# A change to a kernel

A Trainium2 kernel in Tile. Each change is traced through the code before it is run; then its result is given, and at the end why.

## The reference

~~~python
import jax, jax.numpy as jnp
from jax import lax
import numpy as np
D_MODEL = 2048
BATCH = 1
SEQ = 512
DEPTH = 2
DEC_BATCH = 8
DEC_SEQ = 16
PAST_LEN = 256
CHUNK = 64
N_A = DEPTH // 2
N_B = DEPTH - N_A
EXPAND_A = 2
E_A = EXPAND_A * D_MODEL
POOL_WINDOWS = (2, 4, 8, 16)
N_POOL_GROUPS = len(POOL_WINDOWS)
G_A = E_A // N_POOL_GROUPS
POOL_PAD = max(POOL_WINDOWS) - 1
N_HEADS = 16
HEAD_DIM = D_MODEL // N_HEADS
W_B = N_HEADS * HEAD_DIM
Q_BLOCK = 128
EPS = 1e-6
F_BIAS_MEAN = 3.0
kernel_name = 'yoco_pool_fox_streaming_step'
def rmsnorm(x, g):
    xf = x.astype(jnp.float32)
    r = lax.rsqrt(jnp.mean(xf * xf, axis=-1, keepdims=True) + EPS)
    return (xf * r).astype(x.dtype) * g
def pool_mix(u, prev, pos0, w_grp, scale):
    B, T, _ = u.shape
    full = jnp.concatenate([prev.astype(u.dtype), u], axis=1)
    cs = jnp.cumsum(full.astype(jnp.float32), axis=1)
    cs = jnp.pad(cs, ((0, 0), (1, 0), (0, 0)))
    end = cs[:, POOL_PAD + 1:]
    uf = u.astype(jnp.float32)
    pos = pos0 + jnp.arange(T)
    outs = []
    for g, w in enumerate(POOL_WINDOWS):
        sl = slice(g * G_A, (g + 1) * G_A)
        start = lax.slice_in_dim(cs, POOL_PAD + 1 - w, POOL_PAD + 1 - w + T, axis=1)[..., sl]
        cnt = jnp.minimum(pos + 1, w).astype(jnp.float32)
        d = (end[..., sl] - start) / cnt[None, :, None] - uf[..., sl]
        outs.append(jnp.einsum('btc,cd->btd', d, w_grp[g].astype(jnp.float32)))
    y = jnp.concatenate(outs, axis=-1) * scale.astype(jnp.float32)
    return y.astype(u.dtype), full[:, -POOL_PAD:]
def fox_attention(q, k, v, Fq, Fk, q_pos, k_pos):
    B, T, H, Dh = q.shape
    scale = HEAD_DIM ** -0.5
    Fk_t = jnp.transpose(Fk, (0, 2, 1))
    def block(args):
        qb, Fqb, pb = args
        s = jnp.einsum('bqhd,bkhd->bhqk', qb, k, preferred_element_type=jnp.float32) * scale
        s = s + jnp.transpose(Fqb, (0, 2, 1))[..., None] - Fk_t[:, :, None, :]
        mask = k_pos[None, :] <= pb[:, None]
        s = jnp.where(mask[None, None], s, -jnp.inf)
        p = jax.nn.softmax(s, axis=-1)
        o = jnp.einsum('bhqk,bkhd->bqhd', p.astype(v.dtype), v, preferred_element_type=jnp.float32)
        return o.astype(q.dtype)
    if T > Q_BLOCK and T % Q_BLOCK == 0:
        nb = T // Q_BLOCK
        qb = jnp.moveaxis(q.reshape(B, nb, Q_BLOCK, H, Dh), 1, 0)
        Fqb = jnp.moveaxis(Fq.reshape(B, nb, Q_BLOCK, H), 1, 0)
        pb = q_pos.reshape(nb, Q_BLOCK)
        o = lax.map(block, (qb, Fqb, pb))
        return jnp.moveaxis(o, 0, 1).reshape(B, T, H, Dh)
    return block((q, Fq, q_pos))
def trunk(x, pos0, pool_prev, past_k, past_v, past_logf, norm_a, w_in_a, w_grp_a, scale_a, w_out_a,
          norm_kv, w_kv, b_f, norm_b, w_in_b, w_out_b, norm_f):
    B, T, _ = x.shape
    new_pool = []
    for l in range(N_A):
        h = rmsnorm(x, norm_a[l])
        z = h @ w_in_a[l]
        u, gate = z[..., :E_A], z[..., E_A:]
        y, st = pool_mix(u, pool_prev[l], pos0, w_grp_a[l], scale_a[l])
        x = x + (y * jax.nn.silu(gate)) @ w_out_a[l]
        new_pool.append(st)
    hk = rmsnorm(x, norm_kv)
    kvf = hk @ w_kv
    k = kvf[..., :W_B].reshape(B, T, N_HEADS, HEAD_DIM)
    v = kvf[..., W_B:2 * W_B].reshape(B, T, N_HEADS, HEAD_DIM)
    logf = jax.nn.log_sigmoid(kvf[..., 2 * W_B:].astype(jnp.float32) + b_f.astype(jnp.float32))
    if past_k is None:
        k_all, v_all, logf_all = k, v, logf
    else:
        k_all = jnp.concatenate([past_k.astype(k.dtype), k], axis=1)
        v_all = jnp.concatenate([past_v.astype(v.dtype), v], axis=1)
        logf_all = jnp.concatenate([past_logf.astype(jnp.float32), logf], axis=1)
    F_all = jnp.cumsum(logf_all, axis=1)
    P = k_all.shape[1] - T
    q_pos = pos0 + jnp.arange(T)
    k_pos = jnp.arange(P + T)
    Fq = F_all[:, P:]
    for l in range(N_B):
        h = rmsnorm(x, norm_b[l])
        z = h @ w_in_b[l]
        q = z[..., :W_B].reshape(B, T, N_HEADS, HEAD_DIM)
        gate = z[..., W_B:]
        o = fox_attention(q, k_all, v_all, Fq, F_all, q_pos, k_pos).reshape(B, T, W_B)
        x = x + (o * jax.nn.silu(gate)) @ w_out_b[l]
    return rmsnorm(x, norm_f), k, v, logf, jnp.stack(new_pool)
def setup_inputs(seed: int = 0) -> dict:
    key = jax.random.key(seed)
    ks = jax.random.split(key, 20)
    f32 = jnp.float32
    nrm = lambda k, s: jax.random.normal(k, s, f32)
    return {
        'x_prompt': nrm(ks[0], (BATCH, SEQ, D_MODEL)),
        'x_sample': nrm(ks[1], (DEC_BATCH, DEC_SEQ, D_MODEL)),
        'cache_k': nrm(ks[2], (DEC_BATCH, PAST_LEN, N_HEADS, HEAD_DIM)),
        'cache_v': nrm(ks[3], (DEC_BATCH, PAST_LEN, N_HEADS, HEAD_DIM)),
        'cache_logf': jax.nn.log_sigmoid(F_BIAS_MEAN + nrm(ks[4], (DEC_BATCH, PAST_LEN, N_HEADS))),
        'state_pool': nrm(ks[5], (N_A, DEC_BATCH, POOL_PAD, E_A)),
        'norm_a': 1.0 + 0.02 * nrm(ks[6], (N_A, D_MODEL)),
        'w_in_a': nrm(ks[7], (N_A, D_MODEL, 2 * E_A)) * D_MODEL ** -0.5,
        'w_grp_a': nrm(ks[8], (N_A, N_POOL_GROUPS, G_A, G_A)) * G_A ** -0.5,
        'scale_a': 1.0 + 0.02 * nrm(ks[9], (N_A, E_A)),
        'w_out_a': nrm(ks[10], (N_A, E_A, D_MODEL)) * E_A ** -0.5,
        'norm_kv': 1.0 + 0.02 * nrm(ks[11], (D_MODEL,)),
        'w_kv': nrm(ks[12], (D_MODEL, 2 * W_B + N_HEADS)) * D_MODEL ** -0.5,
        'b_f': F_BIAS_MEAN + 0.1 * nrm(ks[13], (N_HEADS,)),
        'norm_b': 1.0 + 0.02 * nrm(ks[14], (N_B, D_MODEL)),
        'w_in_b': nrm(ks[15], (N_B, D_MODEL, 2 * W_B)) * D_MODEL ** -0.5,
        'w_out_b': nrm(ks[16], (N_B, W_B, D_MODEL)) * W_B ** -0.5,
        'norm_f': 1.0 + 0.02 * nrm(ks[17], (D_MODEL,)),
    }
def reference(x_prompt, x_sample, cache_k, cache_v, cache_logf, state_pool, norm_a, w_in_a, w_grp_a,
              scale_a, w_out_a, norm_kv, w_kv, b_f, norm_b, w_in_b, w_out_b, norm_f):
    pool_zero = jnp.zeros((N_A, x_prompt.shape[0], POOL_PAD, E_A), x_prompt.dtype)
    y_prompt, k_prompt, v_prompt, logf_prompt, pool_prompt = trunk(
        x_prompt, 0, pool_zero, None, None, None, norm_a, w_in_a, w_grp_a, scale_a, w_out_a,
        norm_kv, w_kv, b_f, norm_b, w_in_b, w_out_b, norm_f)
    y_sample, k_sample, v_sample, logf_sample, pool_sample = trunk(
        x_sample, cache_k.shape[1], state_pool, cache_k, cache_v, cache_logf, norm_a, w_in_a, w_grp_a,
        scale_a, w_out_a, norm_kv, w_kv, b_f, norm_b, w_in_b, w_out_b, norm_f)
    return (y_prompt, y_sample, k_prompt, v_prompt, logf_prompt, pool_prompt,
            k_sample, v_sample, logf_sample, pool_sample)
_drawn_inputs = setup_inputs
def setup_inputs(seed=0):
    import zlib
    import numpy as np
    out = dict(_drawn_inputs(seed))
    spreads = {}
    factors = {'cache_logf': 8.6,
     'norm_a': 2.772,
     'scale_a': 5.918,
     'norm_kv': 2.903,
     'norm_b': 8.0,
     'norm_f': 7.971}
    for name, (base, spread) in spreads.items():
        noise = np.random.default_rng([zlib.crc32(name.encode()), seed]).standard_normal(out[name].shape)
        drawn = base * np.exp(spread * noise) if base else spread * noise
        out[name] = __import__('jax').numpy.asarray(drawn.astype(out[name].dtype))
    for name, factor in factors.items():
        out[name] = (out[name] * factor).astype(out[name].dtype)
    return out
~~~

## The kernel

This version passes the check below. Parts that the changes do not touch are left out, as marked.

~~~python
import numpy as np
from contextlib import ExitStack
import concourse.bass as bass
import concourse.tile as tile
from concourse import mybir
from concourse._compat import with_exitstack
from concourse.masks import make_identity
F32 = mybir.dt.float32
F32R = mybir.dt.float32r
AF = mybir.ActivationFunctionType
ALU = mybir.AluOpType
AX = mybir.AxisListType
PSUM = bass.MemoryType.PSUM
DRAM = bass.MemoryType.DRAM
P = 128
D = 2048
KT = D // P
NP = 512
NB = 8
NI = 16
NS = NB * NI
NT = NP + NS
TT = NT // P
HALF = NT // 2
E_A = 4096
G_A = 1024
PAST = 256
H = 16
# ... lines 29 to 32 left out
UW = PAD + NP + NB * SEG
@with_exitstack
def tile_yoco_step(ctx, tc, i, o):
    nc = tc.nc
    dma = nc.sync.dma_start
    store = nc.sync.dma_start
    const = ctx.enter_context(tc.tile_pool(name="const", bufs=1))
    big = ctx.enter_context(tc.tile_pool(name="big", bufs=1))
    wp = ctx.enter_context(tc.tile_pool(name="wp", bufs=1))
    dram = ctx.enter_context(tc.tile_pool(name="dram", bufs=1, space=DRAM))
    def csel(t, view, pattern, op, fill, base, cm):
        nc.gpsimd.affine_select(out=view, in_=view, pattern=pattern, compare_op=op, fill=fill, base=base,
                                channel_multiplier=cm)
    def newton_rsqrt(pool, v, r, shape, tag):
        a = pool.tile(shape, F32, tag=tag, name=tag)
        nc.scalar.activation(a, v, AF.Sqrt)
        nc.vector.reciprocal(r, a)
        nc.vector.tensor_tensor(a, r, r, op=ALU.mult)
        nc.vector.tensor_tensor(a, a, v, op=ALU.mult)
        nc.vector.tensor_scalar(a, a, -0.5, 1.5, op0=ALU.mult, op1=ALU.add)
        nc.vector.tensor_tensor(r, r, a, op=ALU.mult)
    ident = const.tile([P, P], F32, name="ident")
    make_identity(nc, ident)
    ones = const.tile([P, P], F32, name="ones")
    nc.vector.memset(ones, 1.0)
# ... lines 58 to 65 stand in the diff
        nc.scalar.activation(hi, x, AF.Copy)
        nc.vector.tensor_tensor(lo, x, hi.bitcast(F32), op=ALU.subtract)
    def wchunk(src, nk, nn, scale=None):
        raw = wp.tile([P, nk, nn], F32, tag="raw", name="raw", bufs=4)
        dma(raw, src)
        if scale is not None:
            nc.vector.tensor_tensor(raw, raw, scale.unsqueeze(2).to_broadcast([P, nk, nn]), op=ALU.mult)
        hi = wp.tile([P, nk, nn], F32R, tag="whi", name="whi", bufs=3)
        lo = wp.tile([P, nk, nn], F32R, tag="wlo", name="wlo", bufs=3)
# ... lines 75 to 82 left out
    def tbank():
        return ps.tile([P, 512], F32, tag="t", name="tb", bufs=2)
    def transpose(out, x, n=P):
        nc.tensor.transpose(out, x, ident[:n, :n])
    win = i["w_in_a"][0].rearrange("(kt p) n -> p kt n", p=P)
    wkv = i["w_kv"].rearrange("(kt p) n -> p kt n", p=P)
# ... lines 89 to 91 left out
    xh = big.tile([P, KT, NT], F32R, tag="xh", name="xh")
    xl = big.tile([P, KT, NT], F32R, tag="xl", name="xl")
    acc = big.tile([P, KT, NT], F32, tag="acc", name="acc")
    with tc.tile_pool(name="pa", bufs=1) as pa, tc.tile_pool(name="psa", bufs=1, space=PSUM) as psa:
        count = [0]
        def psmm():
            count[0] += 1
# ... lines 99 to 124 stand in the diff
                transpose(tp[:, j, :], x[:, 4, j * P : (j + 1) * P])
            nc.vector.tensor_copy(acc[:, ks, NP:], tp)
            xg = pa.tile([P, 2, P], F32, tag="tmp", name="xg")
            nc.vector.tensor_tensor(xg, tp, na_c[:, ks].unsqueeze(2).to_broadcast([P, 2, P]), op=ALU.mult)
            split(xh[:, ks, NP:], xl[:, ks, NP:], xg)
            for j in range(2):
                k = 2 * e + j
                tp = tbank()
                for t in range(4):
                    transpose(tp[:, t * P : (t + 1) * P], x[:, t, j * P : (j + 1) * P])
                nc.scalar.activation(xh[:, k, :NP], tp, AF.Copy, scale=na_c[:, k : k + 1])
# ... lines 136 to 152 stand in the diff
                pr = tbank()
                nc.tensor.matmul(pr[:, :P], ones, dg, start=True, stop=True)
                nc.vector.tensor_copy(R[:, t * P : (t + 1) * P], pr[:, :P])
        def gemm_pair(src, nkt, xs, hook=None):
            pp = [psmm(), psmm()]
            for c in range(nkt // 2):
                if hook is not None:
                    hook(c)
                wh, wl = wchunk(src[:, 2 * c : 2 * c + 2, :], 2, 2 * P)
                for b in range(2):
                    for k in range(2):
                        kk = 2 * c + k
                        xhi, xlo = xs(kk)
                        mm3(pp[b], wh[:, k, b * P : (b + 1) * P], wl[:, k, b * P : (b + 1) * P], xhi, xlo, kk == 0,
                            kk == nkt - 1)
            return pp
        def xs(k):
            return xh[:, k, :], xl[:, k, :]
        def u_pair(g, p, last, hook=None):
            c0 = g * G_A + p * 2 * P
            w = 2 << g
            pp = gemm_pair(win[:, :, c0 : c0 + 2 * P], KT, xs, hook)
# ... lines 175 to 177 left out
            for b in range(2):
                ub = pa.tile([P, UW], F32, tag="ub", name="ub")
# ... lines 180 to 219 left out
        def gate_pair(g, p):
            c0 = E_A + g * G_A + p * 2 * P
            pp = gemm_pair(win[:, :, c0 : c0 + 2 * P], KT, xs)
            sg = pa.tile([P, 2, NT], F32, tag="sg", name="sg")
# ... lines 224 to 227 left out
        def y_pair(g, p, sg):
            wg = i["w_grp_a"][0, g].rearrange("(kt p) n -> p kt n", p=P)
            pp = gemm_pair(wg[:, :, p * 2 * P : (p + 1) * 2 * P], 8, lambda k: (d8[0][:, k, :], d8[1][:, k, :]))
            mh = pa.tile([P, 2, NT], F32R, tag="mh", name="mh", bufs=2)
            ml = pa.tile([P, 2, NT], F32R, tag="ml", name="ml", bufs=2)
            for b in range(2):
                t = sg[:, b, :]
                e = g * 8 + p * 2 + b
                nc.vector.scalar_tensor_tensor(halves(t), pp[b][:, :, :HALF], sc_c[:, e : e + 1], halves(t), op0=ALU.mult,
                                               op1=ALU.mult)
                split(mh[:, b, :], ml[:, b, :], t)
            return mh, ml
        def out_pairs(g, p, m, after=None):
            k0 = g * 8 + p * 2
            for c in range(8):
                pp = gemm_pair(wout[:, k0 : k0 + 4, c * 2 * P : (c + 1) * 2 * P], 4,
                               lambda k: (m[k // 2][0][:, k % 2, :], m[k // 2][1][:, k % 2, :]))
                for b in range(2):
                    a = halves(acc[:, 2 * c + b, :])
                    nc.vector.tensor_tensor(a, pp[b][:, :, :HALF], a, op=ALU.add)
                    if after is not None:
                        after(2 * c + b)
# ... lines 250 to 259 stand in the diff
        for g in range(4):
            last = pa.tile([P, 8, PAD], F32, tag="pp", name="last")
            for p in range(4):
                u_pair(g, p, last, start if g + p == 0 else None)
                if pend is not None:
                    out_pairs(*pend)
                    pend = None
            m = []
            for p in range(4):
                sg = gate_pair(g, p)
# ... lines 270 to 272 left out
                m.append(y_pair(g, p, sg))
            pend = (g, 2, m)
        xh = big.tile([P, KT, NT], F32R, tag="xh", name="xh2")
        xl = big.tile([P, KT, NT], F32R, tag="xl", name="xl2")
        sq = pa.tile([P, NT], F32, tag="s0", name="sq")
        def after(k):
            split(xh[:, k, :], xl[:, k, :], acc[:, k, :])
            s = pa.tile([P, NT], F32, tag="tmp", name="sqk")
# ... lines 281 to 287 left out
        v = pa.tile([P, NT], F32, tag="ub", name="v2")
        for s in range(2):
            pr = tbank()
# ... lines 291 to 293 left out
    xres = dram.tile([P, TT, D], F32, name="xres")
    with ExitStack() as ctx2:
        pb = ctx2.enter_context(tc.tile_pool(name="pb", bufs=1))
# ... lines 297 to 300 left out
        scC = dram.tile([P, PAST], F32, name="scC")
        scN = dram.tile([H, NS], F32, name="scN")
        work = []
        def tick():
            while work:
                try:
                    next(work[0])
                    return
                except StopIteration:
                    work.pop(0)
        def proj(src, c0, scale, also=None):
            pp = ps.tile([P, 2, 512], F32, tag="mm", name="mmb", bufs=2)
# ... lines 313 to 322 left out
        def natural(t, n, p_out, s_out, h):
# ... lines 324 to 330 left out
            nc.scalar.activation(n[:, 4, :], b[:, :P], AF.Copy)
            store(p_out[0, :, h, :].rearrange("(t p) d -> p t d", p=P), n[:, :4, :])
            store(s_out[:, :, h, :].rearrange("b s d -> (b s) d"), n[:, 4, :])
        def k_block(h):
            pp = proj(wkv, h * P, nkv_c)
            kt = pb.tile([P, NT], F32, tag="kt", name="kt", bufs=2)
            nc.vector.tensor_tensor(halves(kt), pp[:, :, :HALF], halves(R), op=ALU.mult)
            kh = pb.tile([P, NP], F32R, tag="kh", name="kh")
            kl = pb.tile([P, NP], F32R, tag="kl", name="kl")
            split(kh, kl, kt[:, :NP])
            return kt, kh, kl
        def v_block(h, kt):
            kn = pb.tile([P, TT, P], F32, tag="kn", name="kn")
            pp = proj(wkv, D + h * P, nkv_c, natural(kt, kn, o["k_prompt"], o["k_sample"], h))
            vt = pb.tile([P, NT], F32, tag="vt", name="vt")
            nc.vector.tensor_tensor(halves(vt), pp[:, :, :HALF], halves(R), op=ALU.mult)
            return vt
        def v_rows(h, vt, v):
            vn = pb.tile([P, TT, P], F32, tag="vn", name="vn")
            yield from natural(vt, vn, o["v_prompt"], o["v_sample"], h)
            vh = pb.tile([P, 3, P], F32R, tag="vh", name="vh")
# ... lines 352 to 364 stand in the diff
                for n in range(2):
                    nc.tensor.matmul(pl[32 * q : 32 * q + 32, n, :HALF], wr[:, k, :], acc[:, k, n * HALF : (n + 1) * HALF],
                                     start=(k < 4), stop=(k >= 12))
            lt = pi.tile([P, NT], F32, name="lt")
            nc.vector.tensor_tensor(halves(lt), pl[:, :, :HALF], halves(R), op=ALU.mult)
            sel = pi.tile([P, H], F32, name="sel")
# ... lines 371 to 376 stand in the diff
            bf = pi.tile([P, H], F32, name="bf")
            dma(bf, i["b_f"].partition_broadcast(P))
            NZ = TT * H
            z = pi.tile([P, NZ], F32, name="z")
            nc.vector.tensor_tensor(z.rearrange("p (t h) -> p t h", h=H), pz[:, :NZ].rearrange("p (t h) -> p t h", h=H),
                                    bf.unsqueeze(1).to_broadcast([P, TT, H]), op=ALU.add)
            e = pi.tile([P, NZ], F32, name="e")
# ... lines 384 to 386 left out
            dn = pi.tile([P, NZ], F32, name="dn")
            nc.vector.tensor_scalar_add(dn, e, 2.0)
            nc.vector.reciprocal(dn, dn)
            nc.vector.tensor_tensor(e, e, dn, op=ALU.mult)
            q2 = pi.tile([P, NZ], F32, name="q2")
            nc.vector.tensor_tensor(q2, e, e, op=ALU.mult)
            nc.vector.tensor_scalar_mul(dn, q2, 1.0 / 15)
            for c in (13, 11, 9, 7, 5, 3):
                nc.vector.scalar_tensor_tensor(dn, dn, 1.0 / c, q2, op0=ALU.add, op1=ALU.mult)
            nc.vector.scalar_tensor_tensor(dn, dn, 1.0, e, op0=ALU.add, op1=ALU.mult)
            nc.vector.tensor_scalar_min(z, z, 0.0)
            lf = pi.tile([P, TT, H], F32, name="lf")
# ... lines 399 to 421 stand in the diff
            nc.tensor.matmul(pf[:, 64:128], ones, lfp, start=True, stop=True)
            car = pi.tile([P, 4, H], F32, name="car")
            nc.vector.tensor_copy(car, pf[:, 64:128].rearrange("p (t h) -> p t h", h=H))
            nc.vector.tensor_copy(Fq, pf[:, :64].rearrange("p (t h) -> p t h", h=H))
            for t in range(1, 4):
# ... lines 427 to 462 stand in the diff
                                 stop=True)
            transpose(pq[:H, 2 * P : 3 * P], fn)
            nc.vector.tensor_copy(FqS, pq[:, : 2 * H].rearrange("p (g h) -> p g h", h=H))
# ... lines 466 to 479 stand in the diff
        csel(cm, cm, [[-1, P]], ALU.is_ge, NEG, 0, 1)
        sm = pk.tile([P, 2, NB, NI], F32, name="sm")
        nc.gpsimd.memset(sm, 0.0)
        for g in range(2):
            csel(sm, sm[:, g], [[-32, NB], [-1, NI]], ALU.is_ge, NEG, 128 * g, 1)
            csel(sm, sm[:, g], [[32, NB], [0, NI]], ALU.is_ge, NEG, 31 - 128 * g, -1)
        smf = sm.rearrange("p g b s -> p g (b s)")
# ... lines 487 to 493 stand in the diff
            pp = proj(winb, h * P, nb_c, also)
            sc = float(P) ** -0.5
            nc.vector.scalar_tensor_tensor(qt[:, :HALF], pp[:, 0, :HALF], sc, R[:, :HALF], op0=ALU.mult, op1=ALU.mult)
            nc.vector.scalar_tensor_tensor(qt[:, HALF:], pp[:, 1, : NP - HALF], sc, R[:, HALF:NP], op0=ALU.mult,
                                           op1=ALU.mult)
            nc.vector.scalar_tensor_tensor(qs[:, :, :NI], pp[:, 1, NP - HALF : HALF].rearrange("p (b s) -> p b s", s=NI), sc,
                                           R[:, NP:].rearrange("p (b s) -> p b s", s=NI), op0=ALU.mult, op1=ALU.mult)
            qh = pk.tile([P, NP], F32R, tag="qh", name="qh")
            ql = pk.tile([P, NP], F32R, tag="ql", name="ql")
            split(qh, ql, qt)
            return qt, qh, ql, qs.rearrange("p b s -> p (b s)")
        def gate_block(h, also=None):
            sg = pb.tile([P, NT], F32, tag="vt", name="sgb")
            pp = proj(winb, D + h * P, nb_c, also)
            nc.vector.tensor_tensor(halves(sg), pp[:, :, :HALF], halves(R), op=ALU.mult)
            nc.scalar.activation(sg, sg, AF.Silu)
            if h == H - 1:
# ... lines 511 to 517 stand in the diff
            for q in range(4):
                dma(fs[32 * q : 32 * q + 32, :, :PAST],
# ... lines 520 to 528 stand in the diff
            return vc
        def attn(h, kt, kh, kl, v, q_, fk, fs, kc, vc):
            def turn_keys(kct, g, b):
                a = tbank()
                for j in range(4):
                    transpose(a[:, j * P : (j + 1) * P], kc[:, 8 * g + 4 * b + j, :])
                dst = kct[:, b * 512 : (b + 1) * 512]
                if b % 2:
                    nc.scalar.activation(dst, a, AF.Copy)
                else:
                    nc.vector.tensor_copy(dst, a)
            def running(kct, g):
                sp = psb.tile([P, 512], F32, tag="s", name="sp", bufs=2)
                for q in range(4):
                    b = 4 * g + q
                    nc.tensor.matmul(sp[32 * q : 32 * q + 32, :PAST], qsf[:, 32 * b : 32 * b + 32],
                                     kct[:, q * PAST : (q + 1) * PAST], start=True, stop=True)
                nc.tensor.matmul(sp[:, PAST : PAST + NS], qsf[:, P * g : P * (g + 1)], kt[:, NP:NT], start=True, stop=True)
                nc.vector.scalar_tensor_tensor(s2[:, g, :], sp[:, : PAST + NS], FqS[:, g, h : h + 1], fs[:, g, :],
                                               op0=ALU.add, op1=ALU.subtract)
            def new(t):
# ... lines 550 to 558 left out
                s = pr[t]
                nc.vector.scalar_tensor_tensor(s, sp[:, :kw], Fq[:, t, h : h + 1], fk[:, :kw], op0=ALU.add,
                                               op1=ALU.subtract)
                nc.vector.tensor_tensor(s[:, ts], s[:, ts], cm, op=ALU.add)
                mx = pk.tile([P, 1], F32, tag="mx", name="mx", bufs=2)
                nc.vector.tensor_reduce(mx, s, axis=AX.X, op=ALU.max, negate=True)
                rw = pk.tile([P, 1], F32, tag="rw", name="rw", bufs=2)
                nc.scalar.activation(s, s, AF.Exp, bias=mx, accum_out=rw)
                nc.vector.reciprocal(rw, rw)
                nc.vector.tensor_scalar_mul(s, s, rw)
            def turn_new(t):
                kw = (t + 1) * P
                ts = slice(t * P, kw)
                a = tbank()
                for j in range(t + 1):
                    transpose(a[:, j * P : (j + 1) * P], pr[t][:, j * P : (j + 1) * P])
                n = min(t + 1, 3)
                av = a[:, : n * P].rearrange("p (j q) -> p j q", q=P)
                nc.scalar.activation(pth[:, :n, ts], av, AF.Copy)
                nc.vector.tensor_tensor(ptl[:, :n, ts], av, pth[:, :n, ts].bitcast(F32), op=ALU.subtract)
                if t == 3:
# ... lines 580 to 593 stand in the diff
            kct = pk.tile([P, NB * P], F32, tag="kct", name="kct")
            turn_keys(kct, 1, 0)
            yield
            turn_keys(kct, 1, 1)
            yield
            new(1)
            yield
            running(kct, 1)
            nc.vector.tensor_tensor(s2[:, :, PAST:], s2[:, :, PAST:], smf, op=ALU.add)
            mx = pk.tile([P, 2], F32, tag="mx2", name="mx2", bufs=2)
            nc.vector.tensor_reduce(mx, s2, axis=AX.X, op=ALU.max, negate=True)
            rw = pk.tile([P, 2], F32, tag="rw2", name="rw2", bufs=2)
            for g in range(2):
                nc.scalar.activation(s2[:, g, :], s2[:, g, :], AF.Exp, bias=mx[:, g : g + 1], accum_out=rw[:, g : g + 1])
            nc.vector.reciprocal(rw, rw)
            for g in range(2):
                nc.vector.tensor_scalar_mul(s2[:, g, :], s2[:, g, :], rw[:, g : g + 1])
            yield
            new(2)
# ... lines 613 to 625 stand in the diff
                    transpose(a[:, j * P : (j + 1) * P], s2[:, g, j * P : (j + 1) * P])
                nc.scalar.activation(pts[:, g].rearrange("p j n -> p (j n)"), a[:, : 3 * P], AF.Copy)
                yield
            turn_new(2)
            yield
            turn_new(3)
            yield
            vn, vh, vl = v
            po = psb.tile([P, 512], F32, tag="s", name="po", bufs=2)
            for g in range(2):
                for q in range(4):
                    for kb in range(2):
                        nc.tensor.matmul(po[32 * q : 32 * q + 32, g * P : (g + 1) * P], pts[:, g, kb, 32 * q : 32 * q + 32],
                                         vc[:, 2 * (4 * g + q) + kb, :], start=(kb == 0), stop=False)
# ... lines 640 to 646 stand in the diff
            for j in range(3):
                js = slice(j * P, NP)
                nc.tensor.matmul(op[:, js], vh[:, j, :], pth[:, j, js], start=(j == 0), stop=False)
                nc.tensor.matmul(op[:, js], vh[:, j, :], ptl[:, j, js], start=False, stop=False)
                nc.tensor.matmul(op[:, js], vl[:, j, :], pth[:, j, js], start=False, stop=False)
            nc.tensor.matmul(op[:, 3 * P :], vn[:, 3, :], pt3, start=False, stop=True)
            nc.scalar.activation(og[:, h, :NP], op, AF.Copy)
            a = tbank()
            for g in range(2):
                transpose(a[:, g * P : (g + 1) * P], ob[:, g, :])
            nc.scalar.activation(og[:, h, NP:].rearrange("p (b s) -> p b s", s=NI),
# ... lines 658 to 676 stand in the diff
    ol = big.tile([P, H, NT], F32R, tag="xl", name="ol")
    for h in range(H):
        split(oh[:, h, :], ol[:, h, :], og[:, h, :])
    yn = big.tile([P, TT, D], F32, tag="acc", name="yn")
    with tc.tile_pool(name="pc", bufs=1) as pc, tc.tile_pool(name="psc", bufs=1, space=PSUM) as psc:
        nf = pc.tile([P, D], F32, name="nf")
        dma(nf, i["norm_f"].partition_broadcast(P))
        ssq = pc.tile([P, TT, 4], F32, name="ssq")
# ... lines 685 to 689 left out
        def rows_done(out, t, n):
            y = yn[:, t, n * 512 : (n + 1) * 512]
            nc.vector.tensor_tensor(y, out, y, op=ALU.add)
            junk = pc.tile([P, 512], F32, tag="junk", name="junk", bufs=2)
            nc.scalar.activation(junk, y, AF.Square, accum_out=ssq[:, t, n : n + 1])
            nc.vector.tensor_tensor(y, y, nf[:, n * 512 : (n + 1) * 512], op=ALU.mult)
        def finish_rows(t):
            v = pc.tile([P, 1], F32, tag="v", name="v", bufs=2)
# ... lines 698 to 761 left out
~~~

## The check

Each version is built for the chip and then run in the instruction-level simulator with its race detector on. The run must end, and the outputs must be finite and agree with the reference within bounds. A version can fail by a data race, a semaphore race, a deadlock, NaN or inf, wrong values, a read of memory that it has not written, or a refusal by the build. The simulator fills memory that was never written with NaN and refuses most reads of bytes that still belong to an earlier tile. Tile gives a tile its slot at its first write; tiles of one tag take their slots in the order in which the code first writes them, while other ready work may be reordered; a deadlock over slots is found when the kernel is built. The race detector takes semaphore waits and drains, with what follows from them, as order. Queue order serves between TensorE's matmuls and transposes, except in the row-tile case below; on another engine it does not order a compute instruction's write after an earlier compute instruction's read, whatever the distance. It also counts as data races, when nothing orders them, two engines on one PSUM bank and 32-partition quadrant, reads included; two matmuls from different row tiles of one tiling mode into one bank and quadrant; and two Pool instructions in which different Q7 cores both read or both write the same 16 partitions, the cores being counted from each operand's start partition. A wait on an engine's compute instruction covers its earlier compute instructions. Most reads of SBUF or PSUM bytes last written under another tensor's name are refused, padding included.

## Change 1, to the kernel above

~~~diff
--- before.py
+++ after.py
@@ -58,8 +58,8 @@
     inv = const.tile([P, 16], F32, name="inv")
     for t in range(16):
         nc.vector.memset(inv[:, t : t + 1], 1.0 / (t + 1))
-    cols = const.tile([P, 96], F32, name="cols")
-    na_c, sc_c, nkv_c, nb_c, nf_c = cols[:, 0:16], cols[:, 16:48], cols[:, 48:64], cols[:, 64:80], cols[:, 80:96]
+    cols = const.tile([P, 80], F32, name="cols")
+    na_c, sc_c, nkv_c, nb_c = cols[:, 0:16], cols[:, 16:48], cols[:, 48:64], cols[:, 64:80]
     R = const.tile([P, NT], F32, name="R")
     ps = ctx.enter_context(tc.tile_pool(name="ps", bufs=1, space=PSUM))
     def split(hi, lo, x):
@@ -99,26 +99,28 @@
             if count[0] % 3 == 0:
                 return psa.tile([P, 2, 512], F32, tag="mmx", name="mmx")
             return ps.tile([P, 2, 512], F32, tag="mm", name="mm", bufs=2)
-        def load_rows():
+        def load_rows(names, c0):
             rows = pa.tile([96, P], F32, tag="s0", name="rows")
             r0 = 0
-            for nm in ("norm_a", "scale_a", "norm_kv", "norm_b", "norm_f"):
+            for nm in names:
                 v = i[nm] if len(i[nm].shape) == 1 else i[nm][0]
                 n = v.shape[0] // P
                 dma(rows[r0 : r0 + n, :], v.rearrange("(r c) -> r c", c=P))
                 r0 += n
             pc = tbank()
-            transpose(pc[:, :96], rows, 96)
-            nc.vector.tensor_copy(cols, pc[:, :96])
+            transpose(pc[:, :r0], rows[:r0, :], r0)
+            nc.vector.tensor_copy(cols[:, c0 : c0 + r0], pc[:, :r0])
         xq = [pa.tile([P, 4, TT, 256], F32, tag=t, name="xq") for t in ("dh", "dl")]
-        ssq = pa.tile([P, TT, 8], F32, tag="mh", name="ssq", bufs=2)
+        ssq = pa.tile([P, TT, 2], F32, tag="mh", name="ssq", bufs=2)
         def load_eighth(e):
             x = xq[e // 4][:, e % 4]
             cs = slice(e * 256, (e + 1) * 256)
             dma(x[:, 4, :], i["x_sample"].rearrange("b s d -> (b s) d")[:, cs])
             dma(x[:, :4, :], i["x_prompt"][0].rearrange("(t p) d -> p t d", p=P)[:, :, cs])
             if e == 0:
-                load_rows()
+                load_rows(("norm_a",), 0)
+            if e == 7:
+                load_rows(("scale_a", "norm_kv", "norm_b"), 16)
             ks = slice(2 * e, 2 * e + 2)
             tp = ps.tile([P, 2, P], F32, tag="t", name="tp", bufs=2)
             for j in range(2):
@@ -136,17 +138,16 @@
                 nc.vector.scalar_tensor_tensor(xl[:, k, :NP], tp, na_c[:, k : k + 1], xh[:, k, :NP].bitcast(F32),
                                                op0=ALU.mult, op1=ALU.subtract)
                 nc.vector.tensor_copy(acc[:, k, :NP], tp)
-        def squares(e):
-            x = xq[e // 4][:, e % 4]
+        def squares(q):
             for t in range(TT):
-                junk = pa.tile([P, 256], F32, tag="ub", name="junk")
-                nc.scalar.activation(junk, x[:, t, :], AF.Square, accum_out=ssq[:, t, e : e + 1])
+                junk = pa.tile([P, 4, 256], F32, tag="sg", name="junk")
+                nc.scalar.activation(junk, xq[q][:, :, t, :], AF.Square, accum_out=ssq[:, t, q : q + 1])
         def norm_rows():
             v = pa.tile([P, TT], F32, tag="st", name="v")
             nc.vector.tensor_reduce(v, ssq, axis=AX.X, op=ALU.add)
             nc.vector.tensor_scalar(v, v, 1.0 / D, EPS, op0=ALU.mult, op1=ALU.add)
             rs = pa.tile([P, TT], F32, tag="s1", name="rs")
-            newton_rsqrt(pa, v, rs, [P, TT], "pp")
+            newton_rsqrt(pa, v, rs, [P, TT], "nr")
             for t in range(TT):
                 dg = pa.tile([P, P], F32, tag="us", name="dg")
                 nc.vector.tensor_scalar_mul(dg, ident, rs[:, t : t + 1])
@@ -250,10 +251,9 @@
         d8 = []
         def start(c):
             load_eighth(c)
-            if c:
-                squares(c - 1)
+            if c % 4 == 3:
+                squares(c // 4)
             if c == 7:
-                squares(c)
                 norm_rows()
                 d8.extend(pa.tile([P, 8, NT], F32R, tag=t, name=t) for t in ("dh", "dl"))
         pend = None
@@ -352,13 +352,56 @@
             vl = pb.tile([P, 3, P], F32R, tag="vl", name="vl")
             split(vh, vl, vn[:, :3, :])
             v.extend((vn, vh, vl))
-        k0 = k_block(0)
-        vt0 = v_block(0, k0[0])
-        with tc.tile_pool(name="pi", bufs=1) as pi:
-            wr = pi.tile([P, KT, 32], F32, name="wr")
-            nc.gpsimd.memset(wr, 0.0)
-            dma(wr[:, :, :H], wkv[:, :, 2 * D : 2 * D + H])
-            nc.vector.tensor_tensor(wr[:, :, :H], wr[:, :, :H], nkv_c.unsqueeze(2).to_broadcast([P, KT, H]), op=ALU.mult)
+        def stream_rows(pi):
+            for t in range(TT):
+                for q in range(4):
+                    a = tbank()
+                    for j in range(4):
+                        transpose(a[:, j * P : (j + 1) * P], acc[:, 4 * q + j, t * P : (t + 1) * P])
+                    xr = pi.tile([P, 512], F32, tag="xr", name="xr", bufs=3)
+                    nc.scalar.activation(xr, a, AF.Copy)
+                    dma(xres[:, t, q * 512 : (q + 1) * 512], xr)
+                    yield
+        def forget(pi, wr):
+            tri = pi.tile([P, P], F32, name="tri")
+            nc.gpsimd.memset(tri, 1.0)
+            csel(tri, tri, [[1, P]], ALU.is_ge, 0.0, 0, -1)
+            btri = pi.tile([P, NB, NI], F32, name="btri")
+            nc.gpsimd.memset(btri, 1.0)
+            csel(btri, btri, [[16, NB], [1, NI]], ALU.is_ge, 0.0, 0, -1)
+            csel(btri, btri, [[-16, NB], [0, NI]], ALU.is_ge, 0.0, 0, 1)
+            bm = pi.tile([P, NB], F32, name="bm")
+            nc.gpsimd.memset(bm, 1.0)
+            csel(bm, bm, [[-16, NB]], ALU.is_ge, 0.0, 0, 1)
+            csel(bm, bm, [[16, NB]], ALU.is_ge, 0.0, 15, -1)
+            sel2 = pi.tile([P, 2, 4, 32], F32, name="sel2")
+            nc.gpsimd.memset(sel2, 0.0)
+            csel(sel2, sel2[:, :, :, :NI], [[-64, 2], [-16, 4], [-1, NI]], ALU.not_equal, 1.0, 0, 1)
+            cl = pi.tile([P, 2, NB, H], F32, name="cl")
+            for kb in range(2):
+                dma(cl[:, kb], i["cache_logf"][:, kb * P : (kb + 1) * P, :].rearrange("b p h -> p b h"))
+            cl0, cl1 = (cl[:, kb].rearrange("p b h -> p (b h)") for kb in range(2))
+            pcf = tbank()
+            nc.tensor.matmul(pcf[:, :P], tri, cl0, start=True, stop=True)
+            nc.tensor.matmul(pcf[:, P : 2 * P], ones, cl0, start=True, stop=False)
+            nc.tensor.matmul(pcf[:, P : 2 * P], tri, cl1, start=False, stop=True)
+            nc.tensor.matmul(pcf[:, 2 * P : 3 * P], ones, cl0, start=True, stop=False)
+            nc.tensor.matmul(pcf[:, 2 * P : 3 * P], ones, cl1, start=False, stop=True)
+            fc = pi.tile([P, 2, P], F32, name="fc")
+            nc.vector.tensor_copy(fc, pcf[:, : 2 * P].rearrange("p (k n) -> p k n", n=P))
+            tot = pi.tile([P, NB, H], F32, name="tot")
+            nc.vector.tensor_tensor(tot, pcf[:, 2 * P : 3 * P].rearrange("p (b h) -> p b h", h=H),
+                                    bm.unsqueeze(2).to_broadcast([P, NB, H]), op=ALU.mult)
+            tots = pi.tile([P, H], F32, name="tots")
+            nc.vector.tensor_reduce(tots, tot.rearrange("p b h -> p h b"), axis=AX.X, op=ALU.add)
+            yield
+            pft = tbank()
+            for kb in range(2):
+                transpose(pft[:, kb * P : (kb + 1) * P], fc[:, kb, :])
+            fcs = pi.tile([P, PAST], F32, name="fcs")
+            nc.vector.tensor_copy(fcs, pft[:, :PAST])
+            dma(scC, fcs)
+            yield
             pl = ps.tile([P, 2, 512], F32, tag="mm", name="pl", bufs=2)
             for k in range(KT):
                 q = k % 4
@@ -371,6 +414,7 @@
             nc.gpsimd.memset(sel, 0.0)
             for q in range(4):
                 csel(sel, sel, [[-1, H]], ALU.not_equal, 1.0, -32 * q, 1)
+            yield
             pz = tbank()
             for t in range(TT):
                 nc.tensor.matmul(pz[:, t * H : (t + 1) * H], lt[:, t * P : (t + 1) * P], sel, start=True, stop=True)
@@ -399,23 +443,9 @@
             nc.vector.scalar_tensor_tensor(lf.rearrange("p t h -> p (t h)"), dn, -2.0, z, op0=ALU.mult, op1=ALU.add)
             store(o["logf_prompt"][0].rearrange("(t p) h -> p t h", p=P), lf[:, :4, :])
             store(o["logf_sample"].rearrange("b s h -> (b s) h"), lf[:, 4, :])
-            tri = pi.tile([P, P], F32, name="tri")
-            nc.gpsimd.memset(tri, 1.0)
-            csel(tri, tri, [[1, P]], ALU.is_ge, 0.0, 0, -1)
-            btri = pi.tile([P, NB, NI], F32, name="btri")
-            nc.gpsimd.memset(btri, 1.0)
-            csel(btri, btri, [[16, NB], [1, NI]], ALU.is_ge, 0.0, 0, -1)
-            csel(btri, btri, [[-16, NB], [0, NI]], ALU.is_ge, 0.0, 0, 1)
-            bm = pi.tile([P, NB], F32, name="bm")
-            nc.gpsimd.memset(bm, 1.0)
-            csel(bm, bm, [[-16, NB]], ALU.is_ge, 0.0, 0, 1)
-            csel(bm, bm, [[16, NB]], ALU.is_ge, 0.0, 15, -1)
-            sel2 = pi.tile([P, 2, 4, 32], F32, name="sel2")
-            nc.gpsimd.memset(sel2, 0.0)
-            csel(sel2, sel2[:, :, :, :NI], [[-64, 2], [-16, 4], [-1, NI]], ALU.not_equal, 1.0, 0, 1)
-            cl = pi.tile([P, 2, NB, H], F32, name="cl")
-            for kb in range(2):
-                dma(cl[:, kb], i["cache_logf"][:, kb * P : (kb + 1) * P, :].rearrange("b p h -> p b h"))
+            yield
+            yield
+            yield
             pf = tbank()
             lfp = lf[:, :4, :].rearrange("p t h -> p (t h)")
             nc.tensor.matmul(pf[:, :64], tri, lfp, start=True, stop=True)
@@ -427,36 +457,18 @@
                 if t > 1:
                     nc.vector.tensor_tensor(car[:, t - 1], car[:, t - 1], car[:, t - 2], op=ALU.add)
                 nc.vector.tensor_tensor(Fq[:, t], Fq[:, t], car[:, t - 1], op=ALU.add)
+            yield
             ftp = tbank()
             for t in range(4):
                 transpose(ftp[:H, t * P : (t + 1) * P], Fq[:, t, :])
             fts = pi.tile([H, NP], F32, name="fts")
             nc.vector.tensor_copy(fts, ftp[:H, :])
             dma(scP, fts)
-            cl0, cl1 = (cl[:, kb].rearrange("p b h -> p (b h)") for kb in range(2))
-            pcf = tbank()
-            nc.tensor.matmul(pcf[:, :P], tri, cl0, start=True, stop=True)
-            nc.tensor.matmul(pcf[:, P : 2 * P], ones, cl0, start=True, stop=False)
-            nc.tensor.matmul(pcf[:, P : 2 * P], tri, cl1, start=False, stop=True)
-            nc.tensor.matmul(pcf[:, 2 * P : 3 * P], ones, cl0, start=True, stop=False)
-            nc.tensor.matmul(pcf[:, 2 * P : 3 * P], ones, cl1, start=False, stop=True)
-            fc = pi.tile([P, 2, P], F32, name="fc")
-            nc.vector.tensor_copy(fc, pcf[:, : 2 * P].rearrange("p (k n) -> p k n", n=P))
-            tot = pi.tile([P, NB, H], F32, name="tot")
-            nc.vector.tensor_tensor(tot, pcf[:, 2 * P : 3 * P].rearrange("p (b h) -> p b h", h=H),
-                                    bm.unsqueeze(2).to_broadcast([P, NB, H]), op=ALU.mult)
-            tots = pi.tile([P, H], F32, name="tots")
-            nc.vector.tensor_reduce(tots, tot.rearrange("p b h -> p h b"), axis=AX.X, op=ALU.add)
-            pft = tbank()
-            for kb in range(2):
-                transpose(pft[:, kb * P : (kb + 1) * P], fc[:, kb, :])
-            fcs = pi.tile([P, PAST], F32, name="fcs")
-            nc.vector.tensor_copy(fcs, pft[:, :PAST])
-            dma(scC, fcs)
             pn = tbank()
             nc.tensor.matmul(pn[:, :H], btri.rearrange("p b s -> p (b s)"), lf[:, 4, :], start=True, stop=True)
             fn = pi.tile([P, H], F32, name="fn")
             nc.vector.tensor_tensor(fn, pn[:, :H], tots, op=ALU.add)
+            yield
             pq = tbank()
             for g in range(2):
                 nc.tensor.matmul(pq[:, g * H : (g + 1) * H], sel2[:, g].rearrange("p a b -> p (a b)"), fn, start=True,
@@ -466,14 +478,6 @@
             fns = pi.tile([H, NS], F32, name="fns")
             nc.vector.tensor_copy(fns, pq[:H, 2 * P : 3 * P])
             dma(scN, fns)
-            for t in range(TT):
-                for q in range(4):
-                    a = tbank()
-                    for j in range(4):
-                        transpose(a[:, j * P : (j + 1) * P], acc[:, 4 * q + j, t * P : (t + 1) * P])
-                    xr = pi.tile([P, 512], F32, tag="xr", name="xr", bufs=3)
-                    nc.scalar.activation(xr, a, AF.Copy)
-                    dma(xres[:, t, q * 512 : (q + 1) * 512], xr)
         pk = ctx2.enter_context(tc.tile_pool(name="pk", bufs=1))
         cm = pk.tile([P, P], F32, name="cm")
         nc.gpsimd.memset(cm, 0.0)
@@ -487,7 +491,6 @@
         qss = [pk.tile([P, NB, 32], F32, name=f"qs{j}") for j in range(2)]
         for t in qss:
             nc.gpsimd.memset(t, 0.0)
-        og = big.tile([P, H, NT], F32, tag="acc", name="og")
         def q_block(h, also=None):
             qt = pk.tile([P, NP], F32, tag="qt", name="qt")
             qs = qss[h % 2]
@@ -511,7 +514,7 @@
                 while work:
                     tick()
             nc.vector.tensor_tensor(og[:, h, :], og[:, h, :], sg, op=ALU.mult)
-        def load_keys(h):
+        def load_sums(h):
             fk = pk.tile([P, NP], F32, tag="fk", name="fk")
             dma(fk, scP[h].partition_broadcast(P))
             fs = pk.tile([P, 2, PAST + NS], F32, tag="fs", name="fs")
@@ -520,9 +523,11 @@
                     scC.rearrange("(g q h) k -> q h g k", g=2, q=4)[q, h].partition_broadcast(32))
             for g in range(2):
                 dma(fs[:, g, PAST:], scN[h].partition_broadcast(P))
+            return fk, fs
+        def load_keys(h):
             kc = pk.tile([P, 2 * NB, P], F32, tag="kc", name="kc")
             dma(kc, i["cache_k"][:, :, h, :].rearrange("b (k p) d -> p (b k) d", p=P))
-            return fk, fs, kc
+            return kc
         def load_values(h):
             vc = pk.tile([P, 2 * NB, P], F32, tag="vc", name="vc")
             dma(vc, i["cache_v"][:, :, h, :].rearrange("b (k p) d -> p (b k) d", p=P))
@@ -580,14 +585,15 @@
                     nc.scalar.activation(pt3, a[:, 3 * P :], AF.Copy)
             kct = pk.tile([P, NB * P], F32, tag="kct", name="kct")
             turn_keys(kct, 0, 0)
-            yield
+            if h:
+                yield
             turn_keys(kct, 0, 1)
             yield
             while not q_:
                 yield
             qt, qh, ql, qsf = q_
-            s2 = pk.tile([P, 2, PAST + NS], F32, tag="s2", name="s2")
-            pr = [pk.tile([P, (t + 1) * P], F32, tag=f"p{t}", name="pr") for t in range(4)]
+            s2 = pk2.tile([P, 2, PAST + NS], F32, tag="s2", name="s2")
+            pr = [pk2.tile([P, (t + 1) * P], F32, tag=f"p{t}", name="pr") for t in range(4)]
             running(kct, 0)
             new(0)
             yield
@@ -613,13 +619,13 @@
             yield
             new(3)
             yield
-            pth = pk.tile([P, 3, NP], F32R, tag="pth", name="pth")
-            ptl = pk.tile([P, 3, NP], F32R, tag="ptl", name="ptl")
+            pth = pk2.tile([P, 3, NP], F32R, tag="pth", name="pth")
+            ptl = pk2.tile([P, 3, NP], F32R, tag="ptl", name="ptl")
             turn_new(0)
             turn_new(1)
-            pt3 = pk.tile([P, P], F32, tag="p0", name="pt3")
-            yield
-            pts = pk.tile([P, 2, 3, P], F32, tag="pts", name="pts")
+            pt3 = pk2.tile([P, P], F32, tag="p0", name="pt3")
+            yield
+            pts = pk2.tile([P, 2, 3, P], F32, tag="pts", name="pts")
             for g in range(2):
                 a = tbank()
                 for j in range(3):
@@ -640,7 +646,7 @@
                 nc.tensor.matmul(po[:, g * P : (g + 1) * P], pts[:, g, 2, :], vn[:, 4, :], start=False, stop=True)
                 if g == 0:
                     yield
-            ob = pk.tile([P, 2, P], F32, tag="ob", name="ob")
+            ob = pk2.tile([P, 2, P], F32, tag="ob", name="ob")
             nc.vector.tensor_copy(ob, po[:, : 2 * P].rearrange("p (g d) -> p g d", g=2))
             yield
             op = psb.tile([P, 512], F32, tag="s", name="op", bufs=2)
@@ -658,19 +664,52 @@
                                  a[:, : 2 * P].rearrange("p (b s) -> p b s", s=32)[:, :, :NI], AF.Copy)
             yield
         with tc.manual_schedule(engines={mybir.EngineType.PE}):
-            ks_, vt = k0, vt0
+            with tc.tile_pool(name="pi", bufs=1) as pi:
+                wr = pi.tile([P, KT, 32], F32, name="wr")
+                nc.gpsimd.memset(wr, 0.0)
+                dma(wr[:, :, :H], wkv[:, :, 2 * D : 2 * D + H])
+                nc.vector.tensor_tensor(wr[:, :, :H], wr[:, :, :H], nkv_c.unsqueeze(2).to_broadcast([P, KT, H]), op=ALU.mult)
+                rows = stream_rows(pi)
+                fg = forget(pi, wr)
+                ks_ = k_block(0)
+                work.append(rows)
+                vt = v_block(0, ks_[0])
+                work.clear()
+                next(fg)
+                next(rows)
+                next(rows)
+                next(fg)
+                next(fg)
+                v, q_ = [], []
+                kc, vc = load_keys(0), load_values(0)
+                def both(*gens):
+                    for a in gens[0]:
+                        for g in gens[1:]:
+                            next(g, None)
+                        yield
+                    for g in gens[1:]:
+                        for a in g:
+                            yield
+                work.append(both(fg, rows))
+                q_.extend(q_block(0, v_rows(0, vt, v)))
+                while work:
+                    tick()
+                sums = load_sums(0)
+            pk2 = ctx2.enter_context(tc.tile_pool(name="pk2", bufs=1))
+            og = big.tile([P, H, NT], F32, tag="acc", name="og")
             for h in range(H):
-                keys = load_keys(h)
                 if h:
+                    kc, sums = load_keys(h), load_sums(h)
                     ks_ = k_block(h)
                     vt = v_block(h, ks_[0])
-                v, q_ = [], []
-                rows_ = v_rows(h, vt, v)
-                if 0 < h < H - 1:
-                    gate_block(h - 1, rows_)
-                vc = load_values(h)
-                work.append(attn(h, *ks_, v, q_, *keys, vc))
-                q_.extend(q_block(h, None if 0 < h < H - 1 else rows_))
+                    v, q_ = [], []
+                    rows_ = v_rows(h, vt, v)
+                    if h < H - 1:
+                        gate_block(h - 1, rows_)
+                    vc = load_values(h)
+                work.append(attn(h, *ks_, v, q_, *sums, kc, vc))
+                if h:
+                    q_.extend(q_block(h, None if h < H - 1 else rows_))
             gate_block(H - 2)
             gate_block(H - 1)
     oh = big.tile([P, H, NT], F32R, tag="xh", name="oh")
~~~

### Trace

1. Hunks in order.
- `cols` goes from [P,96] to [P,80] and `nf_c` is dropped.
- `load_rows(names, c0)` runs twice (e=0, e=7), on tag "s0" and one "t" bank. `ssq` becomes [P,TT,2] on tag "mh".
- `squares(q)` covers four eighths, with its junk on tag "sg" ([P,4,256]). The Newton scratch moves from tag "pp" to "nr". `start` calls `squares` at c=3 and c=7.
- The `pi` block becomes generators `stream_rows` and `forget`. The cumulative-sum pieces are reordered and the `xres` stream is now interleaved.
- `og` (tag "acc") is allocated later. `load_keys` is split from `load_sums`.
- `attn` skips one yield for h=0. s2, p0..p3, pth, ptl, pts and ob move to a new pool `pk2`.
- The head-0 projections and `pi` run inside `manual_schedule` on PE, above an open `pk`; `pk2` opens after `pi` closes.

2. Row loads. At e=0, norm_a gives r0=16: `transpose(pc[:, :r0], rows[:r0, :], r0)` takes a [16,128] input and a [16,16] identity, gives [128,16], and fills cols 0:16. At e=7, 32+16+16=64 rows fill cols 16:80. The slices 0:16, 16:48, 48:64 and 64:80 are therefore all written. Is one read too early? `na_c` is read in `load_eighth` after the e=0 call. `sc_c` is first read in `y_pair`, and `nkv_c` and `nb_c` in later phases, all emitted after the e=7 call. The transpose reads exactly the rows that the DMAs write. Each `pc` owns its bank, so no two row tiles share it. Printed lines use no `nf_c`; the final phase loads `nf` itself.

3. Squares. `xq[q][:, :, t, :]` is [P,4,256] with a step of TT*256 elements. At c=3, eighths 0..3 are in xq[0]; at c=7, eighths 4..7 are in xq[1]. The tags "dh"/"dl" are reused by `d8` only after c==7. Each accumulator column sums 1024 elements along the free dimensions, and `norm_rows` reduces two columns: 2048 terms, matching `1.0 / D`. All 5×2 columns are written. The junk takes 4096 B in an "sg" slot of 2*640*4=5120 B. `gate_pair` takes that tag later. Tag "nr" costs 20 B per partition before padding.

4. Space. Could `pi` above an open `pk` overflow? The printed `pi` tiles in bytes: wr 2048, tri 512, btri 512, bm 32, sel2 1024, cl 1024, fc 1024, tot 512, tots 64, fcs 1024, lt 2560, sel 64, bf 64, z/e/dn/q2/lf 5*320=1600, car 256, fts 2048, fn 64, fns 512, xr 3*2048=6144. The sum is 21088. The tiles moved to `pk2`: s2 3072, p0..p3 5120, pth 6144, ptl 6144, pts 3072, ob 1024, together 24576. The old peak held `pk` with those 24576 B, so `pk`+`pi` stays about 3.4 KiB below it. The few left-out lines inside `pi` would need more than that to matter.

5. Generators of `forget`. Does a "t" bank stay live across a yield, so that two slots run out under fixed PE order? `pcf` is read into fc and tot before the first yield. `pft` goes into fcs before the second. `pl` ("mm") goes into lt before the third. `pz` goes into z, `pf` into car and Fq, `ftp` into fts, `pn` into fn and `pq` into FqS and fns, each before its yield. None crosses. The "mm" tiles in order are k, v, pl and q, alternating two slots, each drained by a vector read that needs no later PE work. No cycle forms.

6. Accumulation groups. A start flag clears bits over the bank and quadrants it writes. Interleaved transposes go to "t" banks while `proj` accumulates in "mm" banks, so no foreign start flag hits an open group. `pl` keeps four column tiles in four quadrants of each bank, all with full K and uninterrupted. In `pcf`, each two-matmul group finishes before the next start in that bank. This closes.

7. Generator exhaustion. `rows` yields 20 times. `work.append(rows)` lets `v_block(0)` tick it, then two bare `next(rows)` follow. StopIteration would need more than 18 ticks in one `proj`. The `proj` loop is left out. With KT=16, one tick per k gives 16, and 16+2=18 is still legal. The three `next(fg)` calls use yields 1 to 3 of `forget`. In `both`, `next(g, None)` is safe and the tail loop finishes `rows`; `while work: tick()` drains everything.

8. DRAM sums. scC is written in segment two, scP and scN later. `load_sums(0)` stands after the drain, so all three reads follow their writes in code and Tile adds the waits. Fq and FqS are also complete before `attn(0)` is appended.

9. `og` on "acc". The last readers of `acc` are the `pl` matmuls and the `stream_rows` transposes, all emitted before `og = big.tile(...)`. Its first write is in `attn(0)`, after PE instructions that follow all those readers. No cycle and no stale reader. `attn` and `gate_block` resolve `og` and `pk2` at call time, after both are assigned; `q_block(0)` uses neither.

10. Is `attn(0)` done before `gate_block(0)` reads `og[:, 0, :]`? The old version ran both first `turn_keys` during `q_block(0)`, leaving 15 segments: running0/new0, two turns, new1, running1, new2, new3, pth, two pts, turn2, turn3, po g0, po g1 with ob, op. Now they run in one tick thanks to `if h:`, giving 16. Ticks come from `k_block(1)`, `v_block(1)` and the projection in `gate_block(0)`. Other heads already need 15 from the same three. Equal ticks per projection, with T dividing KT, mean T=8 at least, or 24 ticks. Even if `also` displaced a few, 16 fits. The exact count is in left-out lines. This is the tightest count.

11. Early reloads. `load_keys(1)` and `load_sums(1)` are emitted before `attn(0)` reads kc(0), fk(0) and fs(0). Their slots are given at first write and only after the old tile's accessors finish. Those of kc(0), and the matmuls that feed the vector reads of fk(0) and fs(0), precede head 1's readers in PE order, and the weights for `k_block(1)` do not depend on kc(1). With 8 ticks, new(3) falls on the eighth tick of `k_block(1)`, before kh(1). Were it later, the kh(1) split would only wait: the `v_block(1)` matmuls do not need kh(1).

12. `pk2` reuses `pi` bytes. The s2 writes cover both g and all 384 columns over four quadrants; pr[t] is written whole. pth and ptl are read at `[j, j*P:]`, which turn_new(t) wrote for t≥j. pts and ob are fully written. The pools nest as pb, pk, pk2 and close in reverse after `manual_schedule`.

13. Weighing: no certain fault was found. The riskiest new access is head 0's `og` multiply in `gate_block(0)`; the skipped yield, with three projections of ticks, covers it. The lesser risk is a bare `next(rows)`, closed by 20 yields. The forecast is that the version should pass, with the unseen tick count as the main doubt.

Verdict before the run: it passes the check (chance of passing: 84 in 100).

### Result

The version passed the check.

## Why change 1 passed

A near version produced NaN or inf:

~~~text
NonfiniteError: scP_15441 has 65536 nan elements, 100%
~~~

From that version to this one:

~~~diff
--- before.py
+++ after.py
@@ -148,5 +148,5 @@
             nc.vector.tensor_scalar(v, v, 1.0 / D, EPS, op0=ALU.mult, op1=ALU.add)
             rs = pa.tile([P, TT], F32, tag="s1", name="rs")
-            newton_rsqrt(pa, v, rs, [P, TT], "pp")
+            newton_rsqrt(pa, v, rs, [P, TT], "nr")
             for t in range(TT):
                 dg = pa.tile([P, P], F32, tag="us", name="dg")
@@ -515,5 +515,5 @@
                     tick()
             nc.vector.tensor_tensor(og[:, h, :], og[:, h, :], sg, op=ALU.mult)
-        def load_keys(h):
+        def load_sums(h):
             fk = pk.tile([P, NP], F32, tag="fk", name="fk")
             dma(fk, scP[h].partition_broadcast(P))
@@ -524,7 +524,9 @@
             for g in range(2):
                 dma(fs[:, g, PAST:], scN[h].partition_broadcast(P))
+            return fk, fs
+        def load_keys(h):
             kc = pk.tile([P, 2 * NB, P], F32, tag="kc", name="kc")
             dma(kc, i["cache_k"][:, :, h, :].rearrange("b (k p) d -> p (b k) d", p=P))
-            return fk, fs, kc
+            return kc
         def load_values(h):
             vc = pk.tile([P, 2 * NB, P], F32, tag="vc", name="vc")
@@ -680,5 +682,5 @@
                 next(fg)
                 v, q_ = [], []
-                keys, vc = load_keys(0), load_values(0)
+                kc, vc = load_keys(0), load_values(0)
                 def both(*gens):
                     for a in gens[0]:
@@ -693,9 +695,10 @@
                 while work:
                     tick()
+                sums = load_sums(0)
             pk2 = ctx2.enter_context(tc.tile_pool(name="pk2", bufs=1))
             og = big.tile([P, H, NT], F32, tag="acc", name="og")
             for h in range(H):
                 if h:
-                    keys = load_keys(h)
+                    kc, sums = load_keys(h), load_sums(h)
                     ks_ = k_block(h)
                     vt = v_block(h, ks_[0])
@@ -705,5 +708,5 @@
                         gate_block(h - 1, rows_)
                     vc = load_values(h)
-                work.append(attn(h, *ks_, v, q_, *keys, vc))
+                work.append(attn(h, *ks_, v, q_, *sums, kc, vc))
                 if h:
                     q_.extend(q_block(h, None if h < H - 1 else rows_))
~~~

`pi` now stays open while head 0 starts, so the riskiest access is the first read of the DRAM sums. In `forget`, the three `next(fg)` calls reach the third yield. By then `dma(scC, fcs)` is written in code, but `dma(scP, fts)` and `dma(scN, fns)` come in later segments. This version calls only `load_keys(0)` and `load_values(0)` at that point, and both read inputs. `sums = load_sums(0)` stands after `while work: tick()`, which exhausts `both(fg, rows)`, so every write of scC, scP and scN precedes its read in code and Tile can order the pair.

In the near version `load_keys` also held `dma(fk, scP[h].partition_broadcast(P))` and ran before that drain. The message, scP 100% nan, fits: the simulator fills unwritten memory with NaN, and no earlier write existed for Tile to wait on. The 65536 elements equal P × NP = 128 × 512, likely the broadcast row, since `fts` itself is [16, 512]. scN was likewise unwritten there; the message names only scP.

The deciding rule comes from the check and the code: a generator's write exists for Tile only once its segment has been traced.

On a chip. No chip run of this version is shown, and a pass in the simulator leaves that open.

The trace in hindsight. The forecast was right. Step 8 decided it: `load_sums(0)` follows the drain, so all three sums are written first. Recounted: 21088 B for the printed `pi` tiles, 24576 B for `pk2`, 20 yields of `rows`, 15 old and 16 new segments for head 0. Step 13 ranked the `og` multiply as riskiest, while the near run broke at the access of step 8. Steps 7 and 10 rested on the left-out tick loop of `proj`; "mean T=8 at least" was a guess. The pass settles that `next(rows)` did not run out, that head 0 finishes in time, that the space fits, and that the build finds no slot cycle.

To carry over. When straight-line setup becomes generators advanced by `next` and ticks, list which segment writes each DRAM scratch tensor and check that every load of it is called after that segment has been run.
